# A change to a kernel

A Trainium2 kernel in raw Bass for eight cores. Each change is traced through the code before it is run; then its result is given, and at the end why.

## The inputs

From the reference program:

~~~python
D_MODEL = 2048
BATCH = 4
SEQ = 2048
DEPTH = 1
D_MIX = D_MODEL
HEAD_DIM = 64
D_ATTN = D_MIX // 2
N_Q_HEADS = D_ATTN // HEAD_DIM
N_KV_HEADS = 2
Q_PER_KV = N_Q_HEADS // N_KV_HEADS
D_KV = N_KV_HEADS * HEAD_DIM
WINDOW = 128
BLOCK = WINDOW
D_SGU = D_MIX - D_ATTN
SGU_GROUPS = 8
SGU_GROUP_DIM = D_SGU // SGU_GROUPS
CHUNK = 128
D_IN = D_ATTN + 2 * D_KV + D_ATTN + 3 * D_SGU
EPS = 1e-6
def setup_inputs(seed: int = 0) -> dict:
    key = jax.random.key(seed)
    ks = jax.random.split(key, 14)
    f32 = jnp.float32
    x = jax.random.normal(ks[0], (BATCH, SEQ, D_MODEL), f32)
    c = jax.random.normal(ks[1], (BATCH, D_MODEL), f32)
    norm_g = 1.0 + 0.05 * jax.random.normal(ks[2], (DEPTH, D_MODEL), f32)
    w_ada = 0.5 * D_MODEL ** -0.5 * jax.random.normal(ks[3], (DEPTH, D_MODEL, 3 * D_MODEL), f32)
    b_ada = 0.02 * jax.random.normal(ks[4], (DEPTH, 3 * D_MODEL), f32)
    w_in = D_MODEL ** -0.5 * jax.random.normal(ks[5], (DEPTH, D_MODEL, D_IN), f32)
    attn_sinks = 0.5 * jax.random.normal(ks[6], (DEPTH, N_Q_HEADS), f32)
    sgu_ln_g = 1.0 + 0.05 * jax.random.normal(ks[7], (DEPTH, D_SGU), f32)
    sgu_ln_b = 0.02 * jax.random.normal(ks[8], (DEPTH, D_SGU), f32)
    sgu_w = CHUNK ** -0.5 * jax.random.normal(ks[9], (DEPTH, SGU_GROUPS, CHUNK, CHUNK), f32)
    sgu_b = 1.0 + 0.1 * jax.random.normal(ks[10], (DEPTH, SGU_GROUPS, CHUNK), f32)
    w_out = D_MIX ** -0.5 * jax.random.normal(ks[11], (DEPTH, D_MIX, D_MODEL), f32)
    final_g = 1.0 + 0.05 * jax.random.normal(ks[12], (D_MODEL,), f32)
    return {"x": x, "c": c, "norm_g": norm_g, "w_ada": w_ada, "b_ada": b_ada,
            "w_in": w_in, "attn_sinks": attn_sinks, "sgu_ln_g": sgu_ln_g,
            "sgu_ln_b": sgu_ln_b, "sgu_w": sgu_w, "sgu_b": sgu_b, "w_out": w_out,
            "final_g": final_g}
~~~

## The kernel

This version passes the check below. Parts that the changes do not touch are left out, as marked.

~~~python
import numpy as np
import concourse.bass as bass
import concourse.mybir as mybir
from concourse.bass_utils import run_bass_kernel_spmd
F32 = mybir.dt.float32
BF16 = mybir.dt.bfloat16
U32 = mybir.dt.uint32
ALU = mybir.AluOpType
AF = mybir.ActivationFunctionType
AX = mybir.AxisListType
D = 2048
T = 1024
TH = T + 128
NB = 8
D_IN = 5376
EPS = 1e-6
NCORES = 8
NEG = -1e30
Q0, U0, K0, V0, V1, GA0, VS0, GS0, OUT0 = 0, 8, 16, 17, 18, 19, 27, 35, 43
NU = 32
SC0, SH0, CO0, GT0 = 0, 4, 8, 13
SHM, COM, GTM = 4, 5, 6
SHIFT_AT = {9: 4, 12: 5, 16: 6}
GATE_AT = {23: 0, 28: 1, 30: 2, 33: 3}
OUTS = [(b, h) for h in range(2) for b in range(3)] + [(b, h) for b in range(3, 8) for h in range(2)]
FIN = [max(j for j, o in enumerate(OUTS) if o[0] == b) for b in range(8)]
MIX_AT = {42: 0, 43: 1, 44: 2, 47: 3, 49: 4, 51: 5, 53: 6, 55: 7}
PARTS = [(j, g) for j in range(2) for g in (0, 2, 1, 3)] + [(j, g) for j in range(2) for g in range(4, 8)]
PARTS += [(2, g) for g in (0, 2, 1, 3, 4, 5, 6, 7)] + [(3, g) for g in (2, 3, 0, 4, 5, 1, 6, 7)]
SUMS = [(j, g) for j, g in PARTS if g >= 2]
def alike(i):
    return sum((SUMS[k][0] == 0) == (SUMS[i][0] == 0) for k in range(i))
def unit(i):
    half, r = i // 16, i % 16
    return r // 4, 4 * half + r % 4
STEP_POS = [(int(20.5 + 0.7 * k), int((20.5 + 0.7 * k) % 1 * 16)) for k in range(10)]
# ... lines 37 to 39 left out
def steps(g, ends):
    return [k for k, (sg, kc) in enumerate(STEP_POS) if sg == g and (kc == 15) == ends]
def pr(g):
    return g % 2
def done(g):
    return g + 1 if g < 2 else g - 5
def build_nc():
    nc = bass.Bass("TRN2", target_bir_lowering=False)
    def din(name, shape):
        return nc.dram_tensor(name, list(shape), F32, kind="ExternalInput").ap()
# ... lines 50 to 63 left out
    y_d = nc.dram_tensor("y", [T, D], F32, kind="ExternalOutput").ap()
    def shaped(ap, dims):
        if len(dims) == 1:
            return ap
        names = "abcd"[:len(dims)]
        sizes = dict(zip(names, dims))
        return ap.rearrange("p (%s) -> p %s" % (" ".join(names), " ".join(names)), **sizes)
    def own(name, dims, dtype, parts=128):
        n = int(np.prod(dims))
        return shaped(nc.alloc_sbuf_tensor("sb_" + name, [parts, n], dtype)[:, :], dims)
    def arena(name, nbytes):
        return nc.alloc_sbuf_tensor(name, [128, nbytes // 4], F32)
    def part(ar, off, dims, dtype):
        n = int(np.prod(dims)) * (2 if dtype == BF16 else 4)
        base = ar[:, off // 4:(off + n) // 4]
        if dtype == BF16:
            base = base.bitcast(BF16)
        return shaped(base, dims)
    aT_a = arena("aT", 32768)
    aT = part(aT_a, 0, [16, T], BF16)
    xs = [part(aT_a, 8192 * i, [D], F32) for i in range(3)]
    xn = [part(aT_a, 24576 + 4096 * i, [D], BF16) for i in range(2)]
    hT_a = arena("hTa", 36864)
    hT = part(hT_a, 0, [16, TH], BF16)
    fg_bc = part(hT_a, 0, [D], F32)
    xd = [part(hT_a, 8192 + 8192 * i, [D], F32) for i in range(3)]
    tmp = [part(hT_a, 32768 + 2048 * i, [512], F32) for i in range(2)]
    qT_a = arena("qT", 16384)
    qT = part(qT_a, 0, [8, T], BF16)
    Wnat = part(qT_a, 0, [8, 128], F32)
    Wtmp = part(qT_a, 4096, [8, 128], F32)
    vn_a = arena("vn", 16384)
    vn = part(vn_a, 0, [8, 1024], BF16)
    sq = part(vn_a, 0, [D], BF16)
    bl = part(vn_a, 4096, [1024], F32)
    br = part(vn_a, 8192, [1024], F32)
    ring_a = arena("ring", 65536)
    ring = [part(ring_a, s * 16384, [16, 512], BF16) for s in range(4)]
    gate_a = arena("gatea", 8192)
    gate_bc = part(gate_a, 0, [D], F32)
    ring += [part(aT_a, 0, [16, 512], BF16), part(vn_a, 0, [16, 512], BF16), part(gate_a, 0, [16, 256], BF16)]
    acc = [part(aT_a, 16384 + 4096 * i, [T], F32) for i in range(4)] + [part(gate_a, 4096 * i, [T], F32) for i in range(2)]
    kdup = own("kdup", [2, TH], BF16)
    V = own("V", [9, 128], BF16)
    R = own("R", [8, 128], F32)
    WT = own("WT", [8, 128], BF16)
    P = own("P", [3, 4, 132], BF16)
    PTc = own("PTc", [2, 4, 128], BF16)
    PTp = own("PTp", [2, 4, 128], BF16)
    mrow_a = arena("mrow", 4096)
    modrow = part(mrow_a, 0, [2, 512], F32)
    tnh_a = arena("tnha", 4096)
    tnh = part(tnh_a, 0, [1024], F32)
    mixb = [part(mrow_a, 0, [1024], F32), tnh]
    ident = own("ident", [128], BF16)
    identf = own("identf", [128], F32)
    selmat = own("selmat", [128], F32)
    sel = own("sel", [5], F32)
    onec = own("onec", [1], F32)
    mcur = own("mcur", [128], F32)
    mjc = own("mjc", [128], BF16)
    mjp = own("mjp", [128], BF16)
    neg0 = own("neg0", [256], BF16)
    cact_a = arena("cacta", 1152)
    cact = part(cact_a, 0, [16, 36], BF16)
    sqo = part(cact_a, 0, [512], BF16)
    shc = own("shc", [16, 36], BF16)
    qb = own("qb", [8], F32)
    ub = own("ub", [8], F32)
    kb = own("kb", [2], F32)
    c16 = part(hT_a, 0, [128], F32)[0:16]
    b48 = part(hT_a, 512, [128], F32)[0:48]
    ng16 = part(hT_a, 1024, [128], F32)[0:16]
    lg8 = part(hT_a, 1536, [128], F32)[0:8]
    cst = own("cst", [88], F32)
    cT, badaT, ngT, lgT = cst[:, 0:16], cst[:, 16:64], cst[:, 64:80], cst[:, 80:88]
    tT = own("tT", [16], F32)
    cs = own("cs", [16], BF16)
    modT = own("modT", [32], F32)
    geff = own("geff", [16], F32)
    ssq = own("ssq", [16], F32)
    rtmp = own("rtmp", [16], F32)
    rstd = own("rstd", [16], F32)
    fss = own("fss", [8, 4], F32)
    fsum = own("fsum", [8], F32)
    frt = own("frt", [8], F32)
    frs = own("frs", [8], F32)
    mhalf = own("mhalf", [1], F32)
    lnst = own("lnst", [8, 16], F32)
    sinkb = own("sinkb", [16], F32)
    hp = own("hp", [1], F32)
    nmax = own("nmax", [3, 4], F32)
    den = own("den", [3, 4], F32)
    rden = own("rden", [3, 4], F32)
    pp = [nc.alloc_psum_tensor("pp%d" % i, [128, 1024], F32) for i in range(4)]
    def pair(i):
        return pp[i][:, :]
    def pair_bf(i):
        return pp[i][:, :].bitcast(BF16).rearrange("p (c t) -> p c t", t=128)
    def bank(i, a=0, b=512, p=(0, 128)):
        return pp[i // 2][p[0]:p[1], (i % 2) * 512 + a:(i % 2) * 512 + b]
    SC = pp[2][:, :].rearrange("p (h k) -> p h k", h=4)
    PT = bank(6).bitcast(BF16)[:, 0:512].rearrange("p (h q) -> p h q", h=4)
    PV = bank(7, 0, 256)
    def sl(i, n=128):
        return slice(i * n, i * n + n)
    def sem(name):
        return nc.alloc_semaphore(name)
    d_c, d_cst, d_w, d_hp, d_gb, d_fg = sem("d_c"), sem("d_cst"), sem("d_w"), sem("d_hp"), sem("d_gb"), sem("d_fg")
    d_x = [sem("d_x%d" % i) for i in range(3)]
    d_ring = [sem("d_ring%d" % i) for i in range(7)]
    d_xd = [sem("d_xd%d" % i) for i in range(3)]
    d_od = [sem("d_od%d" % i) for i in range(3)]
    pe_su, pe_xt, pe_ada, pe_mt, pe_g = sem("pe_setup"), sem("pe_xt"), sem("pe_ada"), sem("pe_modt"), sem("pe_group")
    pe_S, pe_T, pe_PV, pe_mix, pe_sel, pe_o = sem("pe_scores"), sem("pe_ptrans"), sem("pe_pv"), sem("pe_mix"), sem("pe_gatesel"), sem("pe_out")
    act_gr, act_h = sem("act_gaterow"), sem("act_h")
    act_su, act_sq, act_ev, act_mr, act_t = sem("act_setup"), sem("act_sq"), sem("act_hT"), sem("act_modrow"), sem("act_tanh")
    act_q, act_u, act_hs, act_k, act_e, act_fs = sem("act_q"), sem("act_u"), sem("act_shift"), sem("act_k"), sem("act_exp"), sem("act_fsq")
    dve_su, dve_xn, dve_ev, dve_mod, dve_h = sem("dve_setup"), sem("dve_xn"), sem("dve_hT"), sem("dve_mod"), sem("dve_h")
    dve_q, dve_k, dve_v, dve_ga, dve_gs, dve_u = sem("dve_q"), sem("dve_k"), sem("dve_v"), sem("dve_ga"), sem("dve_gs"), sem("dve_u")
    dve_hs, dve_cb, dve_us = sem("dve_shift"), sem("dve_corr"), sem("dve_ugate")
    pe_sp, act_sp, dve_sp = sem("pe_part"), sem("act_part"), sem("dve_part")
    dve_bs, dve_ag, dve_ln, pool_gt, dve_mx = sem("dve_bnstats"), sem("dve_bnaggr"), sem("dve_ln"), sem("pool_gate"), sem("dve_mixadd")
    dve_cp, dve_max, dve_rd, act_n, dve_pt, dve_at = sem("dve_sel"), sem("dve_max"), sem("dve_rden"), sem("act_norm"), sem("dve_pt"), sem("dve_attn")
    dve_m, dve_a, dve_fr, dve_o = sem("dve_outmul"), sem("dve_resid"), sem("dve_fsum"), sem("dve_y")
    pool_su, pool_rt, pool_rs, pool_e, pool_ln = sem("pool_setup"), sem("pool_rtmp"), sem("pool_rstd"), sem("pool_eps"), sem("pool_lnrstd")
    pool_mix, pool_ml, pool_a, pool_ft, pool_fr = sem("pool_mix"), sem("pool_mixlast"), sem("pool_resid"), sem("pool_ftmp"), sem("pool_frstd")
    def wcol(dram, c0, n=512):
        return dram[:, c0:c0 + n].rearrange("(k p) n -> p k n", p=128)
    XD = ((act_sq, 9), (dve_xn, 9))
    tiles = [("sc0", 1, ()), ("q0", 0, ()), ("sc1", 3, ()), ("q1", 2, ()),
             ("sc2", 1, ((pe_ada, 1),)), ("sc3", 5, ((act_sq, 9), (pe_su, 4))), ("u0", 4, XD),
             ("sh0", 1, ((pe_ada, 3),)), ("u1", 3, ((pe_ada, 2),)), ("sh1", 5, ((pe_ada, 4),)),
             ("kv", 6, ((dve_sp, 36),)), ("sh2", 1, ((pe_ada, 5),)), ("sh3", 5, ((pe_ada, 6),)),
             ("ga0", 1, ((pe_ada, 7),)), ("ga1", 5, ((pe_ada, 8),)), ("g0", 0, ((pe_ada, 9),)),
             ("vs0", 3, ((pe_ada, 12),)), ("vs1", 2, ((pe_ada, 10),)), ("g1", 1, ((pe_g, done(GA0 + 3)),)),
             ("g2", 0, ((pe_ada, 14),)), ("gs0", 1, ((pe_ada, 15),)), ("g3", 0, ((pe_ada, 16),)),
             ("gs1", 0, ((pe_ada, 17),)), ("w0", 3, ((pe_g, done(GS0 - 1)),)), ("w1", 2, ((pe_g, done(GS0 - 1)),)),
             ("w2", 1, ((pe_g, done(GS0 + 3)),)), ("w3", 0, ((pe_g, done(OUT0 - 1)),))]
    tile_at = {}
    uses = [0] * 7
    for name, slot, free in tiles:
        uses[slot] += 1
        tile_at[name] = (slot, 16 * uses[slot], free)
    src_of = {}
    for j in range(4):
        src_of["sh%d" % j] = wcol(wada_d, 512 * j)
        src_of["sc%d" % j] = wcol(wada_d, 2048 + 512 * j)
        src_of["g%d" % j] = wcol(wada_d, 4096 + 512 * j)
        src_of["w%d" % j] = wcol(wout_d, 512 * j)
    for j in range(2):
        src_of["q%d" % j] = wcol(win_d, 512 * j)
        src_of["ga%d" % j] = wcol(win_d, 1280 + 512 * j)
        src_of["u%d" % j] = wcol(win_d, 2304 + 512 * j)
        src_of["vs%d" % j] = wcol(win_d, 3328 + 512 * j)
        src_of["gs%d" % j] = wcol(win_d, 4352 + 512 * j)
    src_of["kv"] = wcol(win_d, 1024, 256)
    def emptied(e, g):
        if g < U0:
            e.wait_ge(act_q if g == 0 else dve_q, 1)
# ... lines 224 to 241 left out
    def shifted(e, c):
        if c % 3 == 2:
            e.wait_ge(act_hs, c // 3 + 1)
        else:
            e.wait_ge(dve_hs, c + 1 - (c + 1) // 3)
    with nc.Block() as block:
# ... lines 248 to 283 left out
        def _(e):
            def load(name):
                slot, _, free = tile_at[name]
                for s, v in free:
                    e.wait_ge(s, v)
                e.dma_start(out=ring[slot], in_=src_of[name]).then_inc(d_ring[slot], 16)
# ... lines 290 to 313 left out
            for b in range(9):
                e.wait_ge(act_sq, b + 1)
                e.tensor_scalar(out=rtmp[:, b:b + 1], in0=ssq[:, b:b + 1], scalar1=1.0 / D, scalar2=EPS,
                                op0=ALU.mult, op1=ALU.add).then_inc(pool_rt, 1)
                e.wait_ge(pool_rt, b + 1)
                e.tensor_tensor(out=rstd[:, b:b + 1], in0=rtmp[:, b:b + 1], in1=mhalf, op=ALU.pow).then_inc(pool_rs, 1)
# ... lines 320 to 323 left out
            def gate(t):
                e.wait_ge(act_gr, t + 1)
                e.wait_ge(d_gb, 16)
                o = gate_bc[:, sl(t, 512)]
                e.tensor_tensor(out=o, in0=o, in1=modrow[:, t % 2], op=ALU.add).then_inc(pool_gt, 1)
# ... lines 329 to 332 left out
            for b in range(NB):
                e.wait_ge(dve_ag, b + 1)
                e.tensor_scalar(out=lnst[:, b, 14:15], in0=lnst[:, b, 13:14], scalar1=1.0, scalar2=EPS,
                                op0=ALU.mult, op1=ALU.add).then_inc(pool_e, 1)
                e.wait_ge(pool_e, b + 1)
                e.tensor_tensor(out=lnst[:, b, 15:16], in0=lnst[:, b, 14:15], in1=mhalf, op=ALU.pow).then_inc(pool_ln, 1)
# ... lines 339 to 349 left out
            def mix(b):
                e.wait_ge(dve_mx, b + 1)
                m = mixb[b % 2].rearrange("p (a b) -> p a b", a=8)
                n = 7 if b == 0 else 8
                e.wait_ge(dve_us, n)
                e.tensor_tensor(out=aT[:, 8:8 + n, sl(b)], in0=m[:, 0:n], in1=aT[:, 8:8 + n, sl(b)],
                                op=ALU.mult).then_inc(pool_mix, 1)
                if b == 0:
                    e.wait_ge(dve_us, 8)
                    e.tensor_tensor(out=aT[:, 15, sl(b)], in0=m[:, 7], in1=aT[:, 15, sl(b)],
                                    op=ALU.mult).then_inc(pool_ml, 1)
            def norm(b):
                e.wait_ge(dve_fr, b + 1)
                e.tensor_scalar(out=frt[:, b:b + 1], in0=fsum[:, b:b + 1], scalar1=1.0 / D, scalar2=EPS,
                                op0=ALU.mult, op1=ALU.add).then_inc(pool_ft, 1)
                e.wait_ge(pool_ft, b + 1)
                e.tensor_tensor(out=frs[:, b:b + 1], in0=frt[:, b:b + 1], in1=mhalf, op=ALU.pow).then_inc(pool_fr, 1)
# ... lines 367 to 382 left out
        def _(e):
            def copy(out, in_, scale=1.0):
                return e.activation(out=out, in_=in_, func=AF.Copy, scale=scale)
# ... lines 386 to 393 left out
            def square(b):
                e.wait_ge(d_x[b % 3], 16 * (b // 3 + 1))
                if b >= 1:
                    e.wait_ge(act_sq, b)
                e.activation(out=sq, in_=xs[b % 3], func=AF.Square, accum_out=ssq[:, b:b + 1]).then_inc(act_sq, 1)
            def mod_row(m, rows, src):
                e.wait_ge(pe_ada, rows)
                if m >= 2:
                    e.wait_ge(*((pe_mt, m - 1) if m < GTM + 2 else (pool_gt, m - GTM - 1)))
                copy(modrow[:, m % 2], src).then_inc(act_mr, 1)
            def scale(j):
                e.wait_ge(dve_mod, 2 * j + 2)
                if j == 0:
                    e.wait_ge(dve_ev, 9)
                    e.wait_ge(act_ev, 9)
                c = 4 * j + 3
                copy(hT[:, c], hT[:, c], geff[:, c:c + 1]).then_inc(act_h, 1)
            def add_shift(c):
                e.wait_ge(dve_mod, 9)
                e.wait_ge(pe_g, done(V1))
                e.activation(out=hT[:, c], in_=hT[:, c], func=AF.Identity, bias=modT[:, c:c + 1]).then_inc(act_hs, 1)
            def first_part(g):
                for h in range(2):
                    e.wait_ge(pe_sp, 2 * SUMS.index((0, g)) + h + 1)
                    copy(acc[g - 2][:, sl(h, 512)], bank(4 + h), 0.125).then_inc(act_sp, 1)
            square(0)
            for b in range(9):
                if b < 8:
                    square(b + 1)
                e.wait_ge(pe_xt, b + 1)
                copy(hT[:, 0:8, sl(b)], pair_bf(b % 2)[:, 0:8, :]).then_inc(act_ev, 1)
                if b == 6:
                    e.wait_ge(pool_su, 16)
                    copy(WT, Wtmp, 0.5).then_inc(act_su, 1)
                if b == 7:
                    mod_row(0, SC0 + 1, bank(6))
            scale(0)
            e.wait_ge(pe_su, 4)
            copy(R.rearrange("p a b -> p (a b)"), pair(2), 0.5).then_inc(act_su, 1)
            first_part(2)
            first_part(3)
            mod_row(1, SC0 + 2, bank(6))
            scale(1)
            for g in range(4, 8):
                first_part(g)
            for j in range(2, 4):
                mod_row(j, SC0 + j + 1, bank(6))
                scale(j)
            e.wait_ge(pe_g, done(0))
            copy(qT[:, 0], pair(0), 0.125).then_inc(act_q, 1)
            for g in range(U0, GA0):
                if g % 2 == 0 and g < K0:
                    e.wait_ge(pe_g, done(g))
                    copy(aT[:, g], pair(pr(g))).then_inc(act_u, 1)
                if g == K0:
                    e.wait_ge(pe_g, done(K0))
                    for half in range(2):
                        copy(kdup[64 * half:64 * half + 64, 0, 128:TH], pp[pr(K0)][0:64, :]).then_inc(act_k, 1)
                if g == V0:
                    e.wait_ge(pe_g, done(V0))
                    for half in range(2):
                        copy(kdup[64 * half:64 * half + 64, 0, 0:128], bank(2 * pr(V0), 0, 128, p=(0, 64))).then_inc(act_k, 1)
            mod_row(SHM, SH0 + 4, bank(6))
            for c in range(2, 16, 3):
                add_shift(c)
            mod_row(COM, CO0 + 5, bank(4))
            def exps(i):
                if 1 <= i <= NU:
                    e.wait_ge(dve_rd, i)
                    for k in range(4):
                        e.activation(out=P[:, (i - 1) % 3, k, 0:128], in_=P[:, (i - 1) % 3, k, 0:128], func=AF.Copy,
                                     scale=rden[:, (i - 1) % 3, k:k + 1]).then_inc(act_n, 1)
                if i >= NU:
                    return
                e.wait_ge(dve_max, i + 1)
                if i >= 3:
                    e.wait_ge(pe_T, i - 2)
                    e.wait_ge(dve_rd, i - 2)
                for k in range(4):
                    e.activation(out=P[:, i % 3, k, 0:129], in_=SC[:, k, 0:129], func=AF.Exp,
                                 bias=nmax[:, i % 3, k:k + 1], accum_out=den[:, i % 3, k:k + 1]).then_inc(act_e, 1)
            tan = 0
            for g in range(GA0, OUT0):
                for k in steps(g, False):
                    if g not in GATE_AT or STEP_POS[k][1] <= 9:
                        exps(k)
                if g in GATE_AT:
                    t = GATE_AT[g]
                    mod_row(GTM + t, GT0 + t + 1, bank(2 * (1 - pr(g))))
                    e.wait_ge(pe_sel, t + 1)
                    copy(modrow[:, t % 2], bank(2 * (1 - pr(g)) + 1), 0.5).then_inc(act_gr, 1)
                    for k in steps(g, False):
                        if STEP_POS[k][1] > 9:
                            exps(k)
                if g < VS0 or g >= GS0:
                    e.wait_ge(pe_g, done(g))
                    e.wait_ge(dve_ga, min(tan, 8))
                    if tan >= 9:
                        e.wait_ge(dve_us, tan - 8)
                    e.activation(out=tnh, in_=pair(pr(g)), func=AF.Tanh, scale=0.5).then_inc(act_t, 1)
                    tan += 1
                for k in steps(g, True):
                    exps(k)
            for j, (b, h) in enumerate(OUTS):
                for k in steps(OUT0 + j, True):
                    exps(k)
                for i in range(2):
                    n, bt = 2 * j + i, 2 * h + i
                    if n == 31:
                        e.wait_ge(dve_a, 1)
                    else:
                        e.wait_ge(pool_a, n + 1)
                    if n >= 1:
                        e.wait_ge(act_fs, n)
                    e.activation(out=sqo, in_=xd[b % 3][:, sl(bt, 512)], func=AF.Square,
                                 accum_out=fss[:, b, bt:bt + 1]).then_inc(act_fs, 1)
        @block.vector
        def _(e):
            def tt(out, in0, in1, op):
                return e.tensor_tensor(out=out, in0=in0, in1=in1, op=op)
            def cp(out, in_):
                return e.tensor_copy(out=out, in_=in_)
            def ts(out, in0, s1, s2, op0, op1):
                return e.tensor_scalar(out=out, in0=in0, scalar1=s1, scalar2=s2, op0=op0, op1=op1)
            def stt(out, in0, s, in1, op0, op1):
                return e.scalar_tensor_tensor(out=out, in0=in0, scalar=s, in1=in1, op0=op0, op1=op1)
# ... lines 520 to 526 left out
            e.tensor_reduce(out=sel, in_=identf.rearrange("p (r j) -> p j r", r=4)[:, 0:5, :], axis=AX.X, op=ALU.add)
            cp(ident, identf).then_inc(dve_su, 1)
            e.wait_ge(act_su, 1)
            stt(cs, tT, 1.0, cT, ALU.add, ALU.mult).then_inc(dve_su, 1)
            e.wait_ge(dve_su, 4)
            cp(cact[:, :, 4], cs).then_inc(dve_su, 1)
            def normal(b):
                e.wait_ge(pool_rs, b + 1)
                if b >= 2:
                    e.wait_ge(pe_xt, b - 1)
                ts(xn[b % 2], xs[b % 3], rstd[:, b:b + 1], None, ALU.mult, ALU.bypass).then_inc(dve_xn, 1)
            normal(0)
            for b in range(9):
# ... lines 540 to 550 left out
            e.wait_ge(d_hp, 32)
            ts(neg0[:, 0:128], hp[:, 0:1].broadcast_to([128, 128]), -1.0, -NEG, ALU.add, ALU.mult).then_inc(dve_su, 1)
            def scale(j):
                c0 = 16 + 4 * j
                e.wait_ge(pe_mt, j + 1)
                stt(modT[:, c0:c0 + 4], bank(7, c0, c0 + 4), 0.5, badaT[:, c0:c0 + 4], ALU.mult, ALU.add).then_inc(dve_mod, 1)
                e.wait_ge(dve_mod, 2 * j + 1)
                stt(geff[:, 4 * j:4 * j + 4], modT[:, c0:c0 + 4], 1.0, ngT[:, 4 * j:4 * j + 4],
                    ALU.add, ALU.mult).then_inc(dve_mod, 1)
                e.wait_ge(dve_mod, 2 * j + 2)
                e.wait_ge(act_ev, 9)
                e.wait_ge(dve_ev, 9)
                for c in range(4 * j, 4 * j + 3):
                    ts(hT[:, c], hT[:, c], geff[:, c:c + 1], None, ALU.mult, ALU.bypass).then_inc(dve_h, 1)
            def add_part(j, g):
                last = SUMS.index((j - 1, g))
                for h in range(2):
                    e.wait_ge(pe_sp, 2 * SUMS.index((j, g)) + h + 1)
                    e.wait_ge(act_sp if j == 1 else dve_sp, 2 * alike(last) + h + 1)
                    a = acc[g - 2][:, sl(h, 512)]
                    stt(qT[:, g, sl(h, 512)] if j == 3 else a, bank(4 + h), 0.125, a, ALU.mult,
                        ALU.add).then_inc(dve_sp, 1)
            scale(0)
            scale(1)
            for j in range(1, 4):
# ... lines 576 to 579 left out
                if j == 3:
                    e.wait_ge(pe_g, done(1))
                    ts(qT[:, 1], pair(1), 0.125, None, ALU.mult, ALU.bypass).then_inc(dve_q, 1)
            for g in range(U0, GA0):
                if g % 2 == 1 and g < K0:
# ... lines 585 to 590 left out
                if g == V0:
                    e.wait_ge(pe_g, done(V0))
                    for half in range(2):
                        cp(kdup[64 * half:64 * half + 64, 1, 0:128], bank(2 * pr(V0), 0, 128, p=(64, 128))).then_inc(dve_k, 1)
                    ts(V[:, 0:4].rearrange("p a b -> p (a b)"), bank(2 * pr(V0) + 1), 0.5, None, ALU.mult,
                       ALU.bypass).then_inc(dve_v, 1)
                    e.wait_ge(act_k, 4)
                    ts(V[:, 8], bank(2 * pr(V0), 128, 256), 0.5, None, ALU.mult, ALU.bypass).then_inc(dve_v, 1)
                if g == V1:
                    e.wait_ge(pe_g, done(V1))
                    ts(V[:, 4:8].rearrange("p a b -> p (a b)"), bank(2 * pr(V1)), 0.5, None, ALU.mult,
                       ALU.bypass).then_inc(dve_v, 1)
            e.wait_ge(pe_mt, SHM + 1)
            stt(modT[:, 0:16].rearrange("p (j m) -> p j m", j=4), bank(7, 0, 16).rearrange("p (m j) -> p j m", j=4), 0.5,
                badaT[:, 0:16].rearrange("p (j m) -> p j m", j=4), ALU.mult, ALU.add).then_inc(dve_mod, 1)
            e.wait_ge(dve_mod, 9)
            cp(shc[:, :, 4], modT[:, 0:16]).then_inc(dve_mod, 1)
            e.wait_ge(pe_g, done(V1))
            for c in range(16):
                if c % 3 != 2:
                    ts(hT[:, c], hT[:, c], modT[:, c:c + 1], None, ALU.add, ALU.bypass).then_inc(dve_hs, 1)
            e.wait_ge(pe_mt, COM + 1)
            terms = bank(7, 32, 52).rearrange("p (m j) -> p j m", j=5)
            ts(qb.rearrange("p (j m) -> p j m", j=2), terms[:, 1:3], 0.125, None, ALU.mult, ALU.bypass).then_inc(dve_cb, 1)
            cp(kb, bank(7, 56, 58)).then_inc(dve_cb, 1)
            cp(ub.rearrange("p (j m) -> p j m", j=2), terms[:, 3:5]).then_inc(dve_cb, 1)
            e.wait_ge(dve_cb, 2)
            e.wait_ge(act_q, 1)
            e.wait_ge(act_k, 4)
            e.wait_ge(dve_k, 4)
            e.wait_ge(dve_sp, 36)
            e.wait_ge(dve_q, 1)
            for g in range(2):
                ts(kdup[:, g], kdup[:, g], kb[:, g:g + 1], None, ALU.add, ALU.bypass).then_inc(dve_cb, 1)
            for c in range(8):
                ts(qT[:, c], qT[:, c], qb[:, c:c + 1], None, ALU.add, ALU.bypass).then_inc(dve_cb, 1)
            e.wait_ge(dve_v, 3)
            stt(V, bank(6, 0, 128).unsqueeze(1).broadcast_to([128, 9, 128]), 0.5, V, ALU.mult, ALU.add).then_inc(dve_cb, 1)
            mcur_b = mcur.bitcast(U32).unsqueeze(1).broadcast_to([128, 4, 128])
            mjc_b = mjc.unsqueeze(1).broadcast_to([128, 4, 128])
            mjp_b = mjp.unsqueeze(1).broadcast_to([128, 4, 128])
            def select_max(i):
                ghp, n = unit(i)
                e.wait_ge(pe_S, i + 1)
                e.copy_predicated(out=SC[:, :, 0:128], mask=mcur_b, data=SC[:, :, 128:256]).then_inc(dve_cp, 1)
                e.wait_ge(dve_cp, 2 * i + 1)
                s4 = 4 * ghp
                cp(SC[:, :, 128:129].rearrange("p (a b) o -> p a b o", a=2),
                   sinkb[:, s4:s4 + 4].rearrange("p (b a) -> p a b", a=2).unsqueeze(3)).then_inc(dve_cp, 1)
                e.wait_ge(dve_cp, 2 * i + 2)
                if i >= 3:
                    e.wait_ge(act_e, 4 * (i - 2))
                e.tensor_reduce(out=nmax[:, i % 3], in_=SC[:, :, 0:129], axis=AX.X, op=ALU.max,
                                negate=True).then_inc(dve_max, 1)
            def invert(i):
                e.wait_ge(act_e, 4 * i + 4)
                if i >= 3:
                    e.wait_ge(act_n, 4 * (i - 2))
                e.reciprocal(out=rden[:, i % 3], in_=den[:, i % 3]).then_inc(dve_rd, 1)
            def split(i):
                e.wait_ge(pe_T, i + 1)
                if i >= 2:
                    e.wait_ge(pe_PV, i - 1)
                tt(PTc[:, i % 2], PT, mjc_b, ALU.mult).then_inc(dve_pt, 1)
                tt(PTp[:, i % 2], PT, mjp_b, ALU.mult).then_inc(dve_pt, 1)
            def gated(i):
                ghp, n = unit(i)
                e.wait_ge(pe_PV, i + 1)
                e.wait_ge(dve_ga, 2 * ghp + 2)
                o = aT[:, 2 * ghp:2 * ghp + 2, sl(n)]
                tt(o, PV.rearrange("p (c q) -> p c q", c=2), o, ALU.mult).then_inc(dve_at, 1)
            def attend(s):
                if 0 <= s - 1 < NU:
                    invert(s - 1)
                if s < NU:
                    select_max(s)
                if 0 <= s - 3:
                    gated(s - 3)
                if 0 <= s - 2 < NU:
                    split(s - 2)
            def mix_add(g):
                b = MIX_AT[g]
                e.wait_ge(pe_mix, b + 1)
                if b == 1:
                    e.wait_ge(dve_us, 8)
                if b >= 2:
                    e.wait_ge(pool_mix, b - 1)
                    e.wait_ge(pool_ml, 1)
                p = 1 - pr(g)
                for c in range(8):
                    m = stt(mixb[b % 2][:, sl(c)], pp[p][:, sl(c)], lgT[:, c:c + 1], R[:, c], ALU.mult, ALU.add)
                m.then_inc(dve_mx, 1)
            tan = 0
            for g in range(GA0, OUT0):
                for k in steps(g, False):
                    if g not in MIX_AT or STEP_POS[k][1] <= 4:
                        attend(k)
                if g in MIX_AT:
                    mix_add(g)
                    for k in steps(g, False):
                        if STEP_POS[k][1] > 4:
                            attend(k)
                if g < VS0:
                    c = g - GA0
                    tan += 1
                    e.wait_ge(act_t, tan)
                    stt(aT[:, c], tnh, 1.0, pair(pr(g)), ALU.add, ALU.mult).then_inc(dve_ga, 1)
                elif g < GS0:
                    b = g - VS0
                    e.wait_ge(pe_g, done(g))
# ... lines 701 to 704 left out
                    e.wait_ge(pool_ln, b + 1)
                    ts(vn[:, b], pair(pr(g)), lnst[:, b, 12:13], lnst[:, b, 15:16], ALU.subtract, ALU.mult).then_inc(dve_ln, 1)
                else:
                    c = g - GS0
                    tan += 1
                    e.wait_ge(act_t, tan)
                    stt(tnh, tnh, 1.0, pair(pr(g)), ALU.add, ALU.mult).then_inc(dve_gs, 1)
                    e.wait_ge(dve_gs, c + 1)
                    stt(aT[:, 8 + c], aT[:, 8 + c], ub[:, c:c + 1], tnh, ALU.add, ALU.mult).then_inc(dve_us, 1)
                for k in steps(g, True):
                    attend(k)
            def out_scale(j, i):
                n, bt = 2 * j + i, 2 * OUTS[j][1] + i
                e.wait_ge(pe_o, n + 1)
                e.wait_ge(pool_gt, 4)
                if n >= 2:
                    e.wait_ge(pool_a, n - 1)
                tt(tmp[n % 2], bank(2 * pr(OUT0 + j) + i), gate_bc[:, sl(bt, 512)], ALU.mult).then_inc(dve_m, 1)
            def norm_sum(b):
                e.wait_ge(act_fs, 2 * FIN[b] + 2)
                e.tensor_reduce(out=fsum[:, b:b + 1], in_=fss[:, b], axis=AX.X, op=ALU.add).then_inc(dve_fr, 1)
            for j in range(16):
# ... lines 727 to 732 left out
                out_scale(j, 1)
                for k in steps(OUT0 + j, True):
                    attend(k)
                for f in range(NB):
                    if FIN[f] == j - 1:
                        e.wait_ge(pool_fr, f + 1)
                        e.wait_ge(d_fg, 16)
                        o = xd[f % 3]
                        stt(o, o, frs[:, f:f + 1], fg_bc, ALU.mult, ALU.mult).then_inc(dve_o, 1)
            e.wait_ge(dve_m, 32)
            tt(xd[1][:, sl(3, 512)], xd[1][:, sl(3, 512)], tmp[1], ALU.add).then_inc(dve_a, 1)
            norm_sum(7)
            e.wait_ge(pool_fr, 8)
            for q in range(4):
                o = xd[1][:, sl(q, 512)]
                stt(o, o, frs[:, 7:8], fg_bc[:, sl(q, 512)], ALU.mult, ALU.mult).then_inc(dve_o, 1)
        @block.tensor
        def _(e):
            def mm(out, lhs, rhs, start, stop):
                return e.matmul(out, lhsT=lhs, rhs=rhs, start=start, stop=stop)
            def tile(name):
                slot, count, _ = tile_at[name]
                e.wait_ge(d_ring[slot], count)
                return ring[slot]
# ... lines 757 to 759 left out
            for src, k in ((c16, 16), (b48, 48), (ng16, 16), (lg8, 8)):
                t = e.transpose(out=bank(7, col, col + k), in_=src, identity=identf[0:k, 0:k])
                col += k
            t.then_inc(pe_su, 1)
            e.wait_ge(dve_su, 3)
            def row(name, lhs, b, j=0, first=True, last=True):
                w = tile(name)
                for kc in range(16):
                    r = 32 * (kc % 4)
                    m = mm(bank(b, 0, 256 if name == "kv" else 512, p=(r, r + 32)), lhs[:, kc, 4 - j:36 - j], w[:, kc],
                           first and kc < 4, last and kc >= 12)
                m.then_inc(pe_ada, 1)
            def cols(m, col, n):
                e.wait_ge(act_mr, m + 1)
                for c in range(4):
                    i = mm(bank(7, col + n * c, col + n * c + n), modrow[:, m % 2, sl(c)], sel[:, 0:n], True, True)
                return i
            def scale_row(j):
                if j >= 1:
                    e.wait_ge(act_mr, j)
                row("sc%d" % j, cact, 6)
            def scale_cols(j):
                if j >= 1:
                    e.wait_ge(dve_mod, 2 * j - 1)
                cols(j, 16 + 4 * j, 1).then_inc(pe_mt, 1)
            for b in range(9):
# ... lines 786 to 789 left out
                for c in range(16):
                    t = e.transpose(out=pair_bf(b % 2)[:, c, :], in_=xn[b % 2][:, sl(c)], identity=ident)
                t.then_inc(pe_xt, 1)
                if b == 2:
                    e.wait_ge(d_w, 16)
                    for g in range(8):
                        t = e.transpose(out=pp[2][:, sl(g)], in_=Wnat[:, g], identity=identf)
                    t.then_inc(pe_su, 1)
                if b == 6:
                    e.wait_ge(pool_su, 16)
                    for h in range(2):
                        m = mm(bank(4 + h, 0, 512, p=(0, 1)), onec,
                               Wtmp[:, 4 * h:4 * h + 4].rearrange("p a b -> p (a b)"), True, True)
                    m.then_inc(pe_su, 1)
                if b == 7:
# ... lines 805 to 808 left out
            for g in range(8):
                m = mm(pp[2][:, sl(g)], bl[0:2, sl(g)], br[0:2, sl(g)], True, True)
            m.then_inc(pe_su, 1)
            def part_of(j, g):
                w = tile("q%d" % (g // 4))
                n = SUMS.index((j, g)) if g >= 2 else 0
                for h in range(2):
                    b = 4 + h if g >= 2 else 2 * g + h
                    if g >= 2 and n >= 1:
                        e.wait_ge(dve_sp if SUMS[n - 1][0] else act_sp, 2 * alike(n - 1) + h + 1)
                    for kc in range(4 * j, 4 * j + 4):
                        e.wait_ge(*((dve_h, 3 * j + kc % 4 + 1) if kc % 4 < 3 else (act_h, j + 1)))
                        m = mm(bank(b), w[:, kc, sl(g % 4)], hT[:, kc, 128 + h * 512:640 + h * 512],
                               kc == 0 or g >= 2 and kc % 4 == 0, kc == 15 or g >= 2 and kc % 4 == 3)
                    if g >= 2:
                        m.then_inc(pe_sp, 1)
                if g < 2 and j == 3:
                    m.then_inc(pe_g, 1)
            e.wait_ge(act_ev, 9)
            e.wait_ge(dve_ev, 9)
            for i, (j, g) in enumerate(PARTS):
                if i == 1:
                    e.wait_ge(act_su, 3)
                if i == 4:
                    scale_row(1)
                    scale_cols(1)
                if g == 6 and 1 <= j < 3:
                    scale_row(j + 1)
                if g == 7 and 1 <= j < 3:
                    scale_cols(j + 1)
                part_of(j, g)
            def scores(i):
                ghp, n = unit(i)
                g, c0 = ghp // 2, 2 * ghp
                if i == 0:
                    e.wait_ge(dve_cb, 14)
                    e.wait_ge(dve_su, 8)
                else:
                    e.wait_ge(act_e, 4 * i)
                if n == 0:
                    for b in range(2):
                        mm(SC[:, 2 * b:2 * b + 2], ident, neg0.unsqueeze(1).broadcast_to([128, 2, 256]), True, False)
                for c in range(2):
                    for r in range(2):
                        rows = slice(64 * r, 64 * r + 64)
                        m = mm(SC[:, 2 * r + c, :], qT[rows, c0 + c, sl(n)], kdup[rows, g, n * 128:n * 128 + 256],
                               n > 0, n > 0 or c == 1)
                m.then_inc(pe_S, 1)
            def turn(i):
                e.wait_ge(act_n, 4 * i + 4)
                if i >= 1:
                    e.wait_ge(dve_pt, 2 * i)
                for k in range(4):
                    t = e.transpose(out=PT[:, k, :], in_=P[:, i % 3, k, 0:128], identity=ident)
                t.then_inc(pe_T, 1)
            def values(i):
                ghp, n = unit(i)
                g = ghp // 2
                e.wait_ge(dve_pt, 2 * i + 2)
                if i >= 1:
                    e.wait_ge(dve_at, i)
                for kb, src in ((0, PTp), (1, PTc)):
                    for r in range(2):
                        m = mm(PV[64 * r:64 * r + 64, :], V[:, n + kb, 64 * g:64 * g + 64],
                               src[:, i % 2, 2 * r:2 * r + 2].rearrange("p a b -> p (a b)"), kb == 0, kb == 1)
                m.then_inc(pe_PV, 1)
            def attend(s):
                if 0 <= s - 3:
                    values(s - 3)
                if 0 <= s - 2 < NU:
                    turn(s - 2)
                if s < NU:
                    scores(s)
            def terms():
                e.wait_ge(dve_mod, 9)
                cols(COM, 32, 5)
                for g in range(2):
                    for half in range(2):
                        mm(bank(7, 56 + g, 57 + g, p=(64 * half, 64 * half + 64)),
                           modrow[:, COM % 2, 64 * g:64 * g + 64], sel[:, 0:1], True, True)
                mm(bank(6, 0, 128), selmat, modrow[:, COM % 2, 128:256], True, True).then_inc(pe_mt, 1)
            def beside(g, kc):
                if g == GA0 and kc == 4:
                    terms()
                if g in GATE_AT and kc == 9:
                    emptied(e, g - 1)
                    row("g%d" % GATE_AT[g], cact, 2 * (1 - pr(g)))
                for k in steps(g, kc == 15):
                    if kc == STEP_POS[k][1]:
                        attend(k)
                if g in GATE_AT and kc == 13:
                    t = GATE_AT[g]
                    e.wait_ge(act_mr, GTM + t + 1)
                    mm(bank(2 * (1 - pr(g)) + 1), selmat, modrow[:, t % 2], True, True).then_inc(pe_sel, 1)
                if g in MIX_AT and kc == (4 if g < OUT0 else 12):
                    b, p = MIX_AT[g], 1 - pr(g)
                    emptied(e, g - 1)
                    for c in range(8):
                        m = mm(pp[p][:, sl(c)], vn[:, b, sl(c)], WT[:, c], True, True)
                    m.then_inc(pe_mix, 1)
            def begin(g):
                emptied(e, g - 8 if g < U0 + 2 else g - 2)
                if g - 1 in GATE_AT:
                    e.wait_ge(act_gr, GATE_AT[g - 1] + 1)
                if g - 1 in MIX_AT:
                    e.wait_ge(dve_mx, MIX_AT[g - 1] + 1)
            def fm(g, name, j):
                w = tile(name)
                begin(g)
                for kc in range(16):
                    if g == GA0:
                        shifted(e, kc)
                    for h in range(2):
                        m = mm(bank(2 * pr(g) + h), w[:, kc, sl(j)], hT[:, kc, 128 + h * 512:640 + h * 512],
                               kc == 0, kc == 15)
                    if kc < 15:
# ... lines 925 to 927 left out
            def shift_row(g):
                if g in SHIFT_AT:
                    j = SHIFT_AT[g] - SH0
                    if j == 0:
                        e.wait_ge(act_mr, SHM)
                    row("sh%d" % j, cact, 6, j, j == 0, False)
# ... lines 934 to 943 left out
            def vblock(b, out):
                for kc in range(16):
                    m = mm(out, hT[:, kc, sl(b)], w[:, kc, 128:256], kc == 0, kc == 15)
                return m
# ... lines 948 to 961 left out
            e.wait_ge(dve_sp, 36)
            row("q0", shc, 4, 1, True, False)
            row("q1", shc, 4, 2, False, False)
            row("u0", shc, 4, 3, False, False)
# ... lines 966 to 982 left out
            for j, (b, h) in enumerate(OUTS):
# ... lines 984 to 986 left out
                if j == 0:
                    for k0, k1 in ((0, 8), (8, 15), (15, 16)):
# ... lines 989 to 992 left out
                        for t in range(2):
# ... lines 994 to 998 left out
                            if k1 == 16:
                                m.then_inc(pe_o, 1)
                else:
                    for t in range(2):
                        w = tile("w%d" % (2 * h + t))
                        for kc in range(16):
# ... lines 1005 to 1007 left out
                            if t == 0 and kc < 15:
                                beside(g, kc)
                        m.then_inc(pe_o, 1)
                beside(g, 15)
    return nc
_MASKS = None
def _masks(has_prev):
    j = np.arange(128)[:, None]
    i = np.arange(128)[None, :]
    mp = (j > i).astype(np.float32)
    mc = (j <= i).astype(np.float32)
    m0 = mp * (1.0 if has_prev else 0.0)
    return np.ascontiguousarray(np.stack([m0, mp, mc], axis=1).reshape(128, 3 * 128))
def kernel(x, c, norm_g, w_ada, b_ada, w_in, attn_sinks, sgu_ln_g, sgu_ln_b, sgu_w, sgu_b, w_out, final_g):
    x = np.asarray(x, np.float32)
    B, S, _ = x.shape
# ... lines 1024 to 1057 left out
~~~

## The check

Each version is built for the chip and then run in the instruction-level simulator with its race detector on. The run must end, and the outputs must be finite and agree with the reference within bounds. A version can fail by a data race, a semaphore race, a deadlock, NaN or inf, wrong values, a read of memory that it has not written, or a refusal by the build. The simulator fills memory that was never written with NaN and refuses most reads of bytes that still belong to an earlier tile.

## Change 1, to the kernel above

~~~diff
--- before.py
+++ after.py
@@ -107,7 +107,7 @@
     V = own("V", [9, 128], BF16)
     R = own("R", [8, 128], F32)
     WT = own("WT", [8, 128], BF16)
-    P = own("P", [3, 4, 132], BF16)
+    P = own("P", [3, 4, 144], BF16)
     PTc = own("PTc", [2, 4, 128], BF16)
     PTp = own("PTp", [2, 4, 128], BF16)
     mrow_a = arena("mrow", 4096)
@@ -163,19 +163,19 @@
     def bank(i, a=0, b=512, p=(0, 128)):
         return pp[i // 2][p[0]:p[1], (i % 2) * 512 + a:(i % 2) * 512 + b]
     SC = pp[2][:, :].rearrange("p (h k) -> p h k", h=4)
-    PT = bank(6).bitcast(BF16)[:, 0:512].rearrange("p (h q) -> p h q", h=4)
     PV = bank(7, 0, 256)
     def sl(i, n=128):
         return slice(i * n, i * n + n)
     def sem(name):
         return nc.alloc_semaphore(name)
+    d_pt = sem("d_pt")
     d_c, d_cst, d_w, d_hp, d_gb, d_fg = sem("d_c"), sem("d_cst"), sem("d_w"), sem("d_hp"), sem("d_gb"), sem("d_fg")
     d_x = [sem("d_x%d" % i) for i in range(3)]
     d_ring = [sem("d_ring%d" % i) for i in range(7)]
     d_xd = [sem("d_xd%d" % i) for i in range(3)]
     d_od = [sem("d_od%d" % i) for i in range(3)]
     pe_su, pe_xt, pe_ada, pe_mt, pe_g = sem("pe_setup"), sem("pe_xt"), sem("pe_ada"), sem("pe_modt"), sem("pe_group")
-    pe_S, pe_T, pe_PV, pe_mix, pe_sel, pe_o = sem("pe_scores"), sem("pe_ptrans"), sem("pe_pv"), sem("pe_mix"), sem("pe_gatesel"), sem("pe_out")
+    pe_S, pe_PV, pe_mix, pe_sel, pe_o = sem("pe_scores"), sem("pe_pv"), sem("pe_mix"), sem("pe_gatesel"), sem("pe_out")
     act_gr, act_h = sem("act_gaterow"), sem("act_h")
     act_su, act_sq, act_ev, act_mr, act_t = sem("act_setup"), sem("act_sq"), sem("act_hT"), sem("act_modrow"), sem("act_tanh")
     act_q, act_u, act_hs, act_k, act_e, act_fs = sem("act_q"), sem("act_u"), sem("act_shift"), sem("act_k"), sem("act_exp"), sem("act_fsq")
@@ -463,11 +463,17 @@
                     for k in range(4):
                         e.activation(out=P[:, (i - 1) % 3, k, 0:128], in_=P[:, (i - 1) % 3, k, 0:128], func=AF.Copy,
                                      scale=rden[:, (i - 1) % 3, k:k + 1]).then_inc(act_n, 1)
+                    e.wait_ge(act_n, 4 * i)
+                    if i >= 3:
+                        e.wait_ge(pe_PV, i - 2)
+                    for k in range(4):
+                        e.dma_start(out=PTc[:, (i - 1) % 2, k], in_=P[:, (i - 1) % 3, k, 0:128],
+                                    transpose=True).then_inc(d_pt, 16)
                 if i >= NU:
                     return
                 e.wait_ge(dve_max, i + 1)
                 if i >= 3:
-                    e.wait_ge(pe_T, i - 2)
+                    e.wait_ge(d_pt, 64 * (i - 2))
                     e.wait_ge(dve_rd, i - 2)
                 for k in range(4):
                     e.activation(out=P[:, i % 3, k, 0:129], in_=SC[:, k, 0:129], func=AF.Exp,
@@ -648,11 +654,12 @@
                     e.wait_ge(act_n, 4 * (i - 2))
                 e.reciprocal(out=rden[:, i % 3], in_=den[:, i % 3]).then_inc(dve_rd, 1)
             def split(i):
-                e.wait_ge(pe_T, i + 1)
+                e.wait_ge(d_pt, 64 * i + 64)
                 if i >= 2:
                     e.wait_ge(pe_PV, i - 1)
-                tt(PTc[:, i % 2], PT, mjc_b, ALU.mult).then_inc(dve_pt, 1)
-                tt(PTp[:, i % 2], PT, mjp_b, ALU.mult).then_inc(dve_pt, 1)
+                tt(PTp[:, i % 2], PTc[:, i % 2], mjp_b, ALU.mult).then_inc(dve_pt, 1)
+                e.wait_ge(dve_pt, 2 * i + 1)
+                tt(PTc[:, i % 2], PTc[:, i % 2], mjc_b, ALU.mult).then_inc(dve_pt, 1)
             def gated(i):
                 ghp, n = unit(i)
                 e.wait_ge(pe_PV, i + 1)
@@ -854,13 +861,6 @@
                         m = mm(SC[:, 2 * r + c, :], qT[rows, c0 + c, sl(n)], kdup[rows, g, n * 128:n * 128 + 256],
                                n > 0, n > 0 or c == 1)
                 m.then_inc(pe_S, 1)
-            def turn(i):
-                e.wait_ge(act_n, 4 * i + 4)
-                if i >= 1:
-                    e.wait_ge(dve_pt, 2 * i)
-                for k in range(4):
-                    t = e.transpose(out=PT[:, k, :], in_=P[:, i % 3, k, 0:128], identity=ident)
-                t.then_inc(pe_T, 1)
             def values(i):
                 ghp, n = unit(i)
                 g = ghp // 2
@@ -875,8 +875,6 @@
             def attend(s):
                 if 0 <= s - 3:
                     values(s - 3)
-                if 0 <= s - 2 < NU:
-                    turn(s - 2)
                 if s < NU:
                     scores(s)
             def terms():
~~~

### Trace

1. Hunks in order.
 - `P` rows grow from 132 to 144 bf16 (3×4 rows).
 - The PSUM view `PT` (bank 6) goes. Semaphore `d_pt` arrives and `pe_T` goes.
 - ACT `exps(i)`: after normalising unit i-1, it waits `act_n` 4i and, for i>=3, `pe_PV` i-2. It then issues four `dma_start(..., transpose=True)` from `P[(i-1)%3]` to `PTc[(i-1)%2]`, each adding 16 to `d_pt`.
 - ACT reuse of `P[i%3]` waits `d_pt` 64(i-2) instead of `pe_T` i-2.
 - DVE `split(i)` waits `d_pt` 64i+64, writes `PTp` from `PTc`, waits `dve_pt` 2i+1, then masks `PTc` in place.
 - PE loses `turn` with its waits on `act_n` 4i+4 and `dve_pt` 2i, and `attend` loses the call.

2. Space: is the 288-byte growth safe?
 - Arenas aT, hT, qT, vn, ring, gate: 32768+36864+16384+16384+65536+8192 = 176128.
 - kdup 4608, V 2304, R 4096, WT 2048, P 3456, PTc and PTp 4096, mrow and tnh 8192: 204928.
 - ident, identf, selmat 1280; sel and onec 24; mcur, mjc, mjp, neg0 1536; cact and shc 2304: 210072.
 - qb, ub, kb 72; cst 352; tT, cs, modT, geff 288; ssq, rtmp, rstd 192; fss, fsum, frt, frs 224; mhalf 4; lnst 512; sinkb and hp 68; nmax, den, rden 144: 211928.
 - The usable size stated by the Trainium skill's SBUF page is about 208 KiB, 212992 bytes. About 1064 bytes remain. Rounding the small tensors to 32 bytes would add under 200. It fits on the printed tensors.

3. Is the transposing DMA legal? It is issued on the ACT queue, bf16, 128 partitions, destination in SBUF. A P row is now 288 bytes, which is 9×32, and the matrix part is 256 bytes. The old 264-byte row would not have kept 32-byte starts. `PTc` rows are 256 bytes. The tensors allocated before `P` all have sizes divisible by 32. No printed DMA elsewhere transposes, so a second crossbar stream is not visible. No refusal follows.

4. Values: `P[q, key]` transposed gives `[key, q]`, the layout that `PT` had. `mjc_b` and `mjp_b` multiply the same layout as before. `PTp` is made from the raw `PTc` first. The in-place `PTc` product comes after `e.wait_ge(dve_pt, 2 * i + 1)`, so the read precedes the overwrite. The arithmetic is unchanged.

5. Is `PTc` overwritten while in use? The DMA of unit i-1 writes slot (i-1)%2, last used by unit i-3. Its issue waits `pe_PV` i-2, meaning `values(i-3)` finished. That in turn waited `dve_pt` 2(i-3)+2, so both DVE products of unit i-3 are finished. At i=3, unit 2 into slot 0 waits for `values(0)`. At i=32, unit 31 into slot 1 waits `pe_PV` 30, which is `values(29)`. Closed.

6. Does the DMA read finished `P`? The fourth normalising activation of unit i-1 takes `act_n` to 4i, and the DMA waits for exactly that. Columns 0 to 127 were all written by the exponentials. Closed by `e.wait_ge(act_n, 4 * i)`.

7. Can the new ACT wait on `pe_PV` lock the engines? `exps(i)` waits for `values(i-3)`, which PE runs at the start of `attend(i)`, before `scores(i)`. `values(i-3)` needs `split(i-3)` and `gated(i-4)`, both in DVE `attend(i-1)`. `split(i-3)` needs the DMAs issued in `exps(i-2)`. Nothing there needs the rest of `exps(i)`. For i<32, ACT soon waits `dve_max` i+1, which already needs `scores(i)` behind `values(i-3)`. For i=32, PE `attend(32)` has no scores, and `values(29)` still depends only on earlier steps. No cycle appears.

8. The removed PE block: `turn` kept PE from rewriting bank 6 before `split(i-1)` and from reading unnormalised `P`. `PT` no longer exists and ACT now carries the `act_n` wait. `values(i)` keeps its own `dve_pt` 2i+2 and `dve_at` i waits. `scores(i)` keeps `act_e` 4i. Those uses are covered.

9. Does `d_pt` count identify a unit? All 32 units share the one semaphore, four DMAs each: unit 0 should bring 64, unit 1 128, unit 31 2048. Question: when `split(u)` waits for 64u+64, can increments of unit u+1 already arrive?
 - `split(0)` waits for 64 in DVE `attend(2)`. The order there is `invert(1)`, `select_max(2)`, then `split(0)`.
 - `invert(1)` raises `dve_rd` to 2. ACT `exps(2)` waits for that, normalises unit 1, waits `act_n` 8 and issues the four DMAs of unit 1. For i=2 there is no `pe_PV` wait and nothing before this issue waits on `d_pt`.
 - So unit 1's four DMAs can be in flight with unit 0's, before or during DVE's wait for 64.

10. Is there a later guard? At i=10, the DMAs of unit 9 need `dve_rd` 10 from `invert(9)` in DVE `attend(10)`, and `pe_PV` 8, meaning `values(7)` done. That implies `split(7)` passed, so `d_pt` had reached 512. Nothing requires unit 8's arrival: `split(8)`, waiting for 576, comes after `invert(9)` in the same `attend(10)`. Units 8 and 9 therefore overlap on one semaphore. At the end, `exps(32)` issues unit 31 while only `split(29)` is assured, and `split(30)` waits for 1984 with units 30 and 31 both able to add.

11. Does queue order separate them? The Trainium skill's DMA page says completion is not FIFO per issuing engine. It warns that two in-flight DMAs sharing one semaphore can let a wait pass before the earlier one has landed, because the later one's engine increments fill the count. It asks for one semaphore per in-flight slot. So 64 may be made of some unit 0 and some unit 1 increments, and `split(0)` could read `PTc[0]` before it landed.

12. The ACT reuse wait has the same weakness. `exps(3)` waits `d_pt` 64 before rewriting `P[0]`, with units 1 and 2 already issued. Here the preceding `pe_PV` 1 wait covers unit 0, but only through `split(0)`'s own wait, which is the ambiguous one. The four DMAs within a unit are harmless alone, since their total is awaited.

13. Ranking: the overlap in steps 9 and 10 follows from issue order for every unit after the first, and its first wait is `split(0)` for 64. The stale `PTc` read or early `P` rewrite is only its consequence. Space, alignment, values and cycles all close. The forecast is a semaphore race on `d_pt`, met at the first overlapping transposes; a pass remains only if the detector takes same-queue DMAs as completing in order.

Verdict before the run: it fails with a semaphore race (chance of passing: 14 in 100).

### Result

The version failed with a semaphore race.

~~~text
SemaphoreRace: DVE (I-1582) waits for semaphore $100 d_pt >= 64, which can be met by Activation (I-563) (incremented it to 16), Activation (I-564) (incremented it to 32), Activation (I-565) (incremented it to 48), Activation (I-566) (incremented it to 64) and also by Activation (I-564) (incremented it to 32), Activation (I-565) (incremented it to 48), Activation (I-566) (incremented it to 64), Activation (I-578) (incremented it to 80): on hardware the wait may pass after either.
~~~

## Trying a fix

Steps 9 and 11 found it. The DVE wait `d_pt` >= 64 is `split(0)`; Activation I-563 to I-566 are unit 0's four transposes, and I-578, counted to 80, is unit 1's first, which can stand in for I-563. Each `PTc` slot needs its own semaphore.

~~~diff
--- before.py
+++ after.py
@@ -169,5 +169,5 @@
     def sem(name):
         return nc.alloc_semaphore(name)
-    d_pt = sem("d_pt")
+    d_pt = [sem("d_pt%d" % i) for i in range(2)]
     d_c, d_cst, d_w, d_hp, d_gb, d_fg = sem("d_c"), sem("d_cst"), sem("d_w"), sem("d_hp"), sem("d_gb"), sem("d_fg")
     d_x = [sem("d_x%d" % i) for i in range(3)]
@@ -469,10 +469,10 @@
                     for k in range(4):
                         e.dma_start(out=PTc[:, (i - 1) % 2, k], in_=P[:, (i - 1) % 3, k, 0:128],
-                                    transpose=True).then_inc(d_pt, 16)
+                                    transpose=True).then_inc(d_pt[(i - 1) % 2], 16)
                 if i >= NU:
                     return
                 e.wait_ge(dve_max, i + 1)
                 if i >= 3:
-                    e.wait_ge(d_pt, 64 * (i - 2))
+                    e.wait_ge(d_pt[(i - 3) % 2], 64 * ((i - 3) // 2 + 1))
                     e.wait_ge(dve_rd, i - 2)
                 for k in range(4):
@@ -655,5 +655,5 @@
                 e.reciprocal(out=rden[:, i % 3], in_=den[:, i % 3]).then_inc(dve_rd, 1)
             def split(i):
-                e.wait_ge(d_pt, 64 * i + 64)
+                e.wait_ge(d_pt[i % 2], 64 * (i // 2 + 1))
                 if i >= 2:
                     e.wait_ge(pe_PV, i - 1)
~~~

Unit u+2 shares unit u's semaphore, but its issue waits `pe_PV` u+1, hence `values(u)` and `split(u)`, so its increments follow all 64 of unit u. This also covers the ACT reuse wait, reached after unit i-1 is issued: those increments follow the ones it counts. Each semaphore ends at 1024. The remaining risks are one more semaphore, and a transpose or data fault that the first message hid. Chance of passing: 83 in 100.

The patched version passed the check.

The run confirms that one semaphore per `PTc` slot, with the two changed waits, passes the check; the patched version was not run on a chip. It cures the fault and gives up neither the transposing DMAs nor the overlap of neighbouring units. The `split` wait and the ACT reuse wait were patched together, so the run proves neither hunk alone. No other printed wait on `d_pt` is left to mend.

## Why change 1 failed

The deciding rule is on the Trainium skill's DMA page: a DMA's engines finish independently, and two in-flight DMAs on one semaphore can fill each other's count. Before the change these lines were safe because `pe_T` gained one count per unit, from PE's last transpose of that unit, and matmuls complete in program order. By that rule a chip can read stale `PTc` in the failing version; this was not run.

The trace in hindsight. Steps 9 and 11 decided it and hold: the next unit's DMAs may be in flight during the wait, and issue order does not separate their completions. The result settles step 13's doubt about same-queue order: the detector does not assume it. Step 12's weak ACT reuse wait is not named in the message. The patched version keeps a wait there on `d_pt[(i - 3) % 2]`, although unit i-1 may already be adding to that semaphore. This is safe because unit i-1's increments are ordered after the ones counted, through `pe_PV` and `split(i-3)`. The patched version keeps the 144-wide `P`, the transposes and the in-place mask, so its pass agrees with steps 2 to 8 as far as the check goes. Step 3 rested partly on left-out lines for other transposing streams, and step 13 on a guess about the detector.

To carry over. When DMAs share a cumulative semaphore, check for each wait that every increment it does not count is ordered after the wait, or after the increments that it counts. Issue order on one queue gives neither.
